# A change to a kernel

A Trainium2 kernel in Tile. Each change is traced through the code before it is run; then its result is given, and at the end why.

## The inputs

From the reference program:

~~~python
D_MODEL = 1024
BATCH = 1
SEQ = 1024
DEPTH = 1
N_MIXERS = 4
EPS = 1e-6
POOL_WINDOWS = (2, 4, 8, 16)
POOL_GROUP = D_MODEL // len(POOL_WINDOWS)
S5_GROUP = 16
S5_GROUPS = D_MODEL // S5_GROUP
S5_STATE = 64
S5_DT_MIN = 1e-3
S5_DT_MAX = 1e-1
LRU_WIDTH = D_MODEL
LRU_BLOCKS = 4
LRU_BLOCK = LRU_WIDTH // LRU_BLOCKS
LRU_CONV = 4
LRU_C = 8.0
SB_HEADS = 16
SB_HEAD_DIM = D_MODEL // SB_HEADS
SB_Q_BLOCK = 128
FFN_HIDDEN = 2816
FFN_CONV = 3
kernel_name = "interleaved_pool_s5_rglru_stickbreak_trunk"
~~~

The reference program's inputs, by name, type and shape:

~~~text
x: float32 [1, 1024, 1024]
norm_mix_g: float32 [1, 1024]
norm_ffn_g: float32 [1, 1024]
pool_w: float32 [1, 4, 256, 256]
pool_b: float32 [1, 1024]
pool_scale: float32 [1, 1024]
s5_lam_re: float32 [0, 64, 64]
s5_lam_im: float32 [0, 64, 64]
s5_log_dt: float32 [0, 64]
s5_b_re: float32 [0, 64, 64, 16]
s5_b_im: float32 [0, 64, 64, 16]
s5_c_re: float32 [0, 64, 16, 64]
s5_c_im: float32 [0, 64, 16, 64]
s5_d: float32 [0, 1024]
s5_w_out: float32 [0, 1024, 2048]
s5_b_out: float32 [0, 2048]
lru_w_in: float32 [0, 1024, 2048]
lru_conv_w: float32 [0, 4, 1024]
lru_conv_b: float32 [0, 1024]
lru_w_a: float32 [0, 4, 256, 256]
lru_b_a: float32 [0, 1024]
lru_w_x: float32 [0, 4, 256, 256]
lru_b_x: float32 [0, 1024]
lru_lam: float32 [0, 1024]
lru_w_out: float32 [0, 1024, 1024]
sb_w_qkv: float32 [0, 1024, 3072]
sb_q_g: float32 [0, 64]
sb_k_g: float32 [0, 64]
sb_w_o: float32 [0, 1024, 1024]
ffn_w_in: float32 [1, 1024, 5632]
ffn_conv_w: float32 [1, 3, 5632]
ffn_conv_b: float32 [1, 5632]
ffn_w_out: float32 [1, 2816, 1024]
~~~

## The kernel

This version passes the check below.

~~~python
from contextlib import ExitStack, nullcontext
import concourse.bass as bass
import concourse.tile as tile
from concourse import mybir
from concourse._compat import with_exitstack
F32 = mybir.dt.float32
F32R = mybir.dt.float32r
BF16 = mybir.dt.bfloat16
AF = mybir.ActivationFunctionType
ALU = mybir.AluOpType
PSUM = bass.MemoryType.PSUM
P = 128
S = 1024
D = 1024
F = 2816
NS = S // P
NK = D // P
NF = F // P
NG = 4
GRP = D // NG
WINDOWS = (2, 4, 8, 16)
HALO = 16
EPS = 1e-6
FOLD = 2 * D**0.5
CW, CB, GM = 0, 3 * 2 * NF, 4 * 2 * NF
GF = GM + NK
NPAR = GF + NK
WIDE = P + HALO
SHORT = P + HALO // 2
NSHORT = 2 * NG - 2
FAC = NG * WIDE // 2
ID = FAC + 2 * NG * HALO
BD = ID + P
NOPS_A = 3
XBUFS = 5
BY_DMA = 4
PAD = 24
NH = 512
HALVES = [slice(0, NH), slice(NH, D)]
NP2 = NF // 2
def woven(t):
    return t.rearrange("p (a b) -> p b a", a=2)
def apart(bank):
    return bank.rearrange("p (b a) -> p a b", a=2)
def halved(t, n=2):
    return t.rearrange("p (a b) -> p a b", a=n)
@with_exitstack
def trunk_kernel(ctx: ExitStack, tc: tile.TileContext, x, consts, par, rows, pool_w, w_in, w_out, out):
    nc = tc.nc
    const = ctx.enter_context(tc.tile_pool(name="const", bufs=1))
    dram = ctx.enter_context(tc.tile_pool(name="dram", bufs=1, space=bass.MemoryType.DRAM))
    ps_x = ctx.enter_context(tc.tile_pool(name="ps_x", bufs=2, space=PSUM))
    nop_a = ctx.enter_context(tc.tile_pool(name="nop_a", bufs=1))
    hls = ctx.enter_context(tc.tile_pool(name="hls", bufs=1))
    work = ctx.enter_context(tc.tile_pool(name="work", bufs=1, side="right"))
    mid = ExitStack()
    n2_pool = mid.enter_context(tc.tile_pool(name="n2_pool", bufs=1, side="right"))
    pre = ExitStack()
    pp = pre.enter_context(tc.tile_pool(name="pre", bufs=1))
    ps_p = pre.enter_context(tc.tile_pool(name="ps_p", bufs=3, space=PSUM))
    def bank2(name):
        return ps_p.tile([P, 2 * NH], F32, tag="ps", name=name)
    def raw_tile(name):
        return work.tile([P, 2, D], F32, tag="raw", name=name, bufs=2)
    def hl_tile(name):
        return hls.tile([P, 2, NH], F32R, tag="hl", name=name, bufs=7)
    def split(src, name, log=None):
        t = hl_tile(name)
        nc.scalar.activation(t[:, 0, :], src, AF.Copy)
        m = nc.vector.tensor_tensor(t[:, 1, :], src, t[:, 0, :].bitcast(F32), ALU.subtract)
        if log is not None:
            log.append(m.ins)
        return t
    xs = {}
    def load_x(j):
        if j < 2 or j >= 2 + XBUFS:
            xs[j] = hls.tile([P, D], F32, tag="hl", name=f"x{j}", bufs=7)
        else:
            xs[j] = pp.tile([P, D], F32, tag="x", name=f"x{j}", bufs=XBUFS)
        for cols in HALVES if j == 0 else [slice(0, D)]:
            nc.sync.dma_start(xs[j][:, cols], x[j * P : (j + 1) * P, cols])
    cst = pp.tile([P, BD], F32, tag="cst", name="cst")
    band = pp.tile([P, NG, WIDE], F32, tag="band", name="band")
    def affine(t, src, op, fill, base, pattern, step):
        nc.gpsimd.affine_select(out=t, in_=src, compare_op=op, fill=fill, base=base, pattern=pattern, channel_multiplier=step)
    rows_raw = raw_tile("rows_raw")
    scale = rows_raw[:, 0, :GRP]
    gain8 = rows_raw[:NK, 1, 2 * P : 3 * P]
    rows8, bias8 = (rows_raw[:NK, 1, i * NH : i * NH + 2 * P].rearrange("k (r p) -> k r p", p=P) for i in range(2))
    bias8 = bias8.bitcast(F32R)
    idle = work.tile([P, NH], BF16, tag="sum", name="idle", bufs=3)
    nc.gpsimd.memset(idle, 0.0)
    nc.vector.memset(scale, 0.0)
    eps_t = const.tile([P, 1], F32, tag="eps", name="eps_t")
    nc.vector.memset(eps_t, D * EPS)
    warm = pp.tile([P, 1], F32, tag="warm", name="warm")
    with tc.issue_after(nc.scalar.dma_start(scale[:NG, :], rows[0].rearrange("(g d) -> g d", d=GRP)).ins):
        nc.scalar.activation(warm, eps_t, AF.Sqrt)
    nc.gpsimd.dma_start(rows8, rows.rearrange("r (k p) -> k r p", p=P))
    pick = pp.tile([P, NG], F32, tag="pick", name="pick")
    nc.gpsimd.memset(pick, 0.0)
    affine(pick, pick, ALU.not_equal, 1.0, 0, [[1, NG]], -1)
    bias_hl = pp.tile([P, D], F32R, tag="bias_hl", name="bias_hl")
    nc.gpsimd.memset(bias_hl.bitcast(F32), 0.0)
    for g, w in enumerate(WINDOWS):
        m = band[:, g, :]
        nc.gpsimd.memset(m, FOLD / w)
        affine(m, m, ALU.is_ge, 0.0, 0, [[1, WIDE]], -1)
        affine(m, m, ALU.is_gt, 0.0, w, [[-1, WIDE]], 1)
        affine(m, m, ALU.not_equal, FOLD / w - FOLD, 0, [[1, WIDE]], -1)
    par_sb = const.tile([P, NPAR + PAD], F32, tag="par", name="par_sb")
    wp_raw = raw_tile("wp_raw").rearrange("p a (c d) -> p (a c) d", d=GRP)
    idle_ps = bank2("idle_ps")[:, :NH]
    def keep_warm(n):
        for _ in range(n):
            nc.tensor.matmul(idle_ps, idle[:, :P], idle, start=True, stop=True)
    keep_warm(7)
    load_x(0)
    nc.sync.dma_start(cst[:, :ID], consts[:, :ID])
    load_x(1)
    nc.sync.dma_start(par_sb[:, GM:NPAR], par[:, GM:])
    nc.sync.dma_start(cst[:, ID:], consts[:, ID:])
    for g in range(0, NG, 2):
        nc.sync.dma_start(wp_raw[:, 2 * g : 2 * g + 4, :], pool_w[g : g + 2].rearrange("g (k p) d -> p (g k) d", p=P))
    load_x(2)
    band0 = cst[:, :FAC].bitcast(BF16).rearrange("p (g s) -> p g s", s=WIDE)
    fac = cst[:, FAC:ID].rearrange("p (c t) -> p c t", t=HALO)
    ident = cst[:, ID:]
    marks = {}
    def rstd_of(src, name, halves=False):
        junk = pp.tile([P, D], BF16, tag="junk", name=f"junk_{name}")
        st = pp.tile([P, 8], F32, tag="st", name=f"st_{name}", bufs=8)
        part, first, ms, root, q, inv, half = (st[:, i : i + 1] for i in range(7))
        bias = eps_t
        if halves:
            bias = first
            nc.scalar.activation(junk[:, :NH], src[:, :NH], AF.Square, accum_out=half)
            nc.vector.tensor_scalar(first, half, D * EPS, None, op0=ALU.add)
            src, junk = src[:, NH:], junk[:, NH:]
        nc.scalar.activation(junk, src, AF.Square, accum_out=part)
        marks[name] = nc.scalar.activation(root, part, AF.Sqrt, bias=bias).ins
        nc.vector.tensor_scalar(ms, part, first if halves else D * EPS, None, op0=ALU.add)
        nc.vector.scalar_tensor_tensor(q, root, root, ms, op0=ALU.mult, op1=ALU.add)
        nc.vector.reciprocal(inv, q)
        return root, inv
    def normed(out, src, r):
        return nc.vector.tensor_scalar(out, src, r[0], r[1], op0=ALU.mult, op1=ALU.mult).ins
    bands, stats = {}, {}
    def mixer_norm(j):
        t = bands[j] = pp.tile([P, NG, WIDE], F32, tag="bandr", name=f"bandr{j}", bufs=2)
        for groups in [slice(0, 2), slice(2, 4)] if j == 0 else [slice(0, NG)]:
            marks[f"band{j}"] = normed(t[:, groups, :], (band if j else band0)[:, groups, :], stats[j])
    def slots(name):
        ps, last = bank2(name), ps_x.tile([P, NH], F32, tag="X", name=f"{name}x")
        return [
            halved(ps)[:, :, : NSHORT // 2 * SHORT].rearrange("p b (c t) -> p b c t", t=SHORT),
            last[:, : 2 * WIDE].rearrange("p (c t) -> p c t", t=WIDE),
        ]
    def parted(t, n):
        return t[:, :NSHORT, :n].rearrange("p (b c) t -> p b c t", b=2), t[:, NSHORT:, : min(2 * n, t.shape[2])]
    def windows(ps, src, weights, n):
        for c in range(NK):
            b, i = divmod(c, NSHORT // 2)
            o, cols = (ps[0][:, b, i], min(n, SHORT)) if c < NSHORT else (ps[1][:, c - NSHORT], n)
            m = nc.tensor.matmul(o[:, :cols], src[:, c * P : (c + 1) * P], weights[:, c // 2, :cols], start=True, stop=True)
        return m.ins
    ones = pp.tile([P, P], F32R, tag="ones", name="ones")
    nc.vector.memset(ones.bitcast(F32), 1.0)
    wps = pp.tile([P, 2 * NG, GRP], F32, tag="wps", name="wps")
    def scale_rows():
        ps = bank2("ps_scale")
        rows_b = [ps[:, g * GRP : (g + 1) * GRP] for g in range(NG)]
        for g in range(NG):
            marks["scale"] = nc.tensor.matmul(rows_b[g], pick[:, g : g + 1].to_broadcast([P, P]), scale, start=True, stop=True).ins
        return rows_b
    def mixer_weights(scale_b, chunks):
        for c in chunks:
            marks["wps"] = nc.vector.scalar_tensor_tensor(
                wps[:, c, :], scale_b[c // 2], par_sb[:, GM + c : GM + c + 1], wp_raw[:, c, :], op0=ALU.mult, op1=ALU.mult
            ).ins
    b8 = rows8[:, 1, :]
    bias_row = dram.tile([1, D], F32, tag="bias_row", name="bias_row")
    biased = {}
    def bias_spread():
        biased["tile"] = work.tile([P, D], F32, tag="ha", name="bias_b", bufs=1)
        nc.sync.dma_start(biased["tile"], bias_row.to_broadcast([P, D]))
    def bias_into(j):
        if j >= BY_DMA:
            biased[j] = nc.gpsimd.dma_start(xs[j], biased["tile"], accum_op=ALU.add).ins
    def pool_bias():
        marks["bias"] = nc.scalar.activation(bias8[:, 0, :], b8, AF.Copy).ins
        marks["bias_dve"] = nc.vector.tensor_tensor(bias8[:, 1, :], b8, bias8[:, 0, :].bitcast(F32), ALU.subtract).ins
        nc.gpsimd.dma_start(bias_row.rearrange("o (k p) -> (o k) p", p=P), b8)
        for l in range(2):
            m = nc.sync.dma_start(bias_hl[l : l + 1, :].bitcast(F32), bias8[:, l, :].bitcast(F32)).ins
        with tc.issue_after(m):
            for j in range(3, NS):
                load_x(j)
                if j == 4:
                    bias_spread()
            marks["loads"] = nc.sync.dma_start(par_sb[:, :GM], par[:, :GM]).ins
    def gain_rows():
        ps = ps_x.tile([P, NH], F32, tag="X", name="ps_gain")[:NK, :P]
        marks["gain_pe"] = nc.tensor.matmul(ps, par_sb[:, GF : GF + NK], ident, start=True, stop=True).ins
        marks["gain"] = nc.scalar.activation(
            gain8.rearrange("k (s a) -> k a s", a=2), ps.rearrange("k (a s) -> k a s", a=2), AF.Copy, scale=FOLD
        ).ins
        gain_row = dram.tile([1, D], F32, tag="gain_row", name="gain_row")
        nc.gpsimd.dma_start(gain_row.rearrange("o (k p) -> (o k) p", p=P), gain8)
        gain_b = pp.tile([P, D], F32, tag="gain_b", name="gain_b")
        marks["gain_load"] = nc.gpsimd.dma_start(gain_b, gain_row.to_broadcast([P, D])).ins
        return gain_b
    ds, gains = {}, []
    def mixer_window(j, ps=None):
        ps = slots(f"psd{j}") if ps is None else ps
        n = WIDE if j < NS - 1 else P
        marks[f"psd{j}"] = windows(ps, xs[j], bands.pop(j), n)
        dh = ds[j] = pp.tile([P, NK, WIDE], F32, tag="dh", name=f"dh{j}", bufs=2)
        if j == 0:
            more, op = fac, ALU.mult
        else:
            more, op = ds["halo"], ALU.add
        for o, m in zip(ps, parted(more, HALO if j == 0 else HALO // 2)):
            o = o[..., : m.shape[-1]]
            marks["first"] = nc.vector.tensor_tensor(o, o, m, op).ins
        for o, i in zip(parted(dh, min(n, SHORT)), ps):
            k = min(n, i.shape[-1])
            marks[f"dh{j}"] = nc.scalar.activation(o[..., :k], i[..., :k], AF.Copy).ins
        ds["halo"] = dh[:, :, P:]
    n2s = {}
    x1_dram = dram.tile([S, D], F32, tag="x1_dram", name="x1_dram")
    def mixer_out(j, stats=True):
        dh = ds.pop(j)
        ps = bank2(f"psy{j}")
        for c in range(NK):
            o = ps[:, c // 2 * GRP : (c // 2 + 1) * GRP]
            m = nc.tensor.matmul(
                o, dh[:, c, :P], wps[:, c, :], start=c % 4 == 0, stop=j >= BY_DMA and c % 4 == 3, skip_group_check=True
            )
        for h in range(0 if j >= BY_DMA else 2):
            cols = slice(h * NH, (h + 1) * NH)
            m = nc.tensor.matmul(ps[:, cols], ones, bias_hl[:, cols], start=False, stop=True, skip_group_check=True)
        marks[f"psy{j}"] = m.ins
        x1 = n2s[j] = xs.pop(j)
        marks[j] = nc.vector.tensor_tensor(x1, ps, x1, ALU.add).ins
        marks[f"x1_{j}"] = nc.sync.dma_start(x1_dram[j * P : (j + 1) * P, :], x1).ins
        if stats:
            mixer_out_stats(j)
    def mixer_out_stats(j):
        n2s[j] = (n2s[j], rstd_of(n2s[j], f"b{j}"))
    def ffn_norm(j):
        x1, r = n2s[j]
        n2 = n2s[j] = pp.tile([P, D], F32, tag="n2", name=f"n2_{j}", bufs=2)
        nc.vector.tensor_tensor(r[1], r[0], r[1], ALU.mult)
        marks[f"n{j}"] = nc.vector.scalar_tensor_tensor(n2, x1, r[1], gains[0], op0=ALU.mult, op1=ALU.mult).ins
    n2f = n2_pool.tile([P, NK, S], F32, tag="n2f", name="n2f")
    nops = {}
    def nop_tile(pool, name):
        return pool.tile([P, 2, 4, NH], F32R, tag="nop", name=name, bufs=NOPS_A if pool is nop_a else 7 - NOPS_A)
    for b in ("B11", "T1", "B21"):
        nops[b] = nop_tile(nop_a, b)
    def ffn_operand(j):
        n2 = n2s.pop(j)
        ps = bank2(f"pst{j}")
        for c in range(NK):
            nc.tensor.transpose(ps[:, c * P : (c + 1) * P], n2[:, c * P : (c + 1) * P], ident)
        ps3 = ps.rearrange("p (c a s) -> p c a s", c=NK, a=2)
        lo, hi = slice(0, 4), slice(4, 8)
        half, q = divmod(j, NS // 2)
        cols = slice(q * P // 2, (q + 1) * P // 2)
        here, first = (n2f[:, :, h * NH : (h + 1) * NH].rearrange("p c (a s) -> p c a s", a=2)[:, :, :, cols] for h in (half, 0))
        if half == 0:
            split_n(nops["B11"], ps3[:, lo], cols)
            split_n(nops["B21"], ps3[:, hi], cols)
            nc.scalar.activation(here, ps3, AF.Copy)
            return
        b11, b12, b22 = first[:, lo], ps3[:, lo], here[:, hi]
        nc.scalar.activation(b22, ps3[:, hi], AF.Copy)
        sub(b11, b11, b12)
        marks["T1"] = split_n(nops["T1"], b11, cols)
        sub(here[:, lo], b22, b12)
    def split_n(t, src, cols=None, ks=slice(None)):
        h, l = (t[:, i, ks] if cols is None else t[:, i].rearrange("p k (a s) -> p k a s", a=2)[:, :, :, cols] for i in range(2))
        hi = nc.scalar.activation(h, src, AF.Copy).ins
        return hi, nc.vector.tensor_tensor(l, src, h.bitcast(F32), ALU.subtract).ins
    order = [j + k * NP2 for j in range(NP2) for k in range(2)]
    raws, sums, aops = {}, {}, {}
    def load_in(n):
        raws[n] = raw_tile(f"win{n}")
        nc.sync.dma_start(raws[n], w_in[order[n]])
    def sub(out, a, b):
        nc.vector.tensor_tensor(out, a, b, ALU.subtract)
    def add(out, a, b):
        nc.vector.tensor_tensor(out, a, b, ALU.add)
    def tmp(name):
        return work.tile([P, NH], F32, tag="sum", name=name, bufs=3)
    def sums_in(n, *names):
        def more(out, a):
            nc.gpsimd.dma_start(out, a, accum_op=ALU.add)
        a11, a12, a21, a22 = (raws[n][:, i, k * NH : (k + 1) * NH] for i in range(2) for k in range(2))
        for name in names:
            if name == "load":
                s3 = sums[n, "S3"] = tmp(f"S3_{n}")
                with tc.issue_after(marks["loads" if n < 2 else f"x1_{NS - 1}"]):
                    nc.sync.dma_start(s3, w_in[order[n]][:, 0, :NH])
            elif name == "S3":
                more(sums[n, "S3"], a21)
            elif name == "S1":
                more(a21, a22)
            elif name == "S2":
                sums[n, "S2"] = a11
                more(a11, a21)
            else:
                sums[n, "S4"] = a12
                more(a12, a11)
    def prep_in(n, op):
        a11, a12, a21, a22 = (raws[n][:, i, k * NH : (k + 1) * NH] for i in range(2) for k in range(2))
        if op in ("S1", "S2") and (n, "S3") not in sums:
            s3 = sums[n, "S3"] = tmp(f"S3_{n}")
            add(s3, a11, a21)
            add(a21, a21, a22)
        if op in ("S2", "S4") and (n, "S2") not in sums:
            sums[n, "S2"] = a11
            add(a11, a21, a11)
        if op == "S4" and (n, "S4") not in sums:
            add(a12, a12, a11)
        if op == "S3":
            src = sums[n, "S3"]
        else:
            src = {"A11": a11, "A12": a12, "S1": a21, "A22": a22, "S2": a11, "S4": a12}[op]
        log = []
        aops[n, op] = split(src, f"{op}s_{n}", log)
        marks[op, n] = log[0]
        if op == "A22" and n + 2 < NF:
            load_in(n + 2)
            sums_in(n + 2, "load", "S3", "S1")
    def product(bank, a, b, opens):
        m = 0
        for k in range(4):
            ks = slice(k * P, (k + 1) * P)
            for i, l in ((0, 0), (0, 1), (1, 0)):
                nc.tensor.matmul(bank, a[:, i, ks], woven(b[:, l, k, :]), start=opens and m == 0, stop=m == 11, skip_group_check=not opens)
                m += 1
    STEPS = {
        "P1": ("A11", "B11", "X"), "P6": ("S2", "T2", "Y"), "P5": ("S1", "T1", "Z"), "P2": ("A12", "B21", "X"),
        "P7": ("S3", "T3", "Y"), "P3": ("S4", "B22", "Z"), "P4": ("A22", "T4", "Y"),
    }
    banks, hid = {}, {}
    def small(tag, name, bufs):
        return work.tile([P, NH], F32, tag=tag, name=name, bufs=bufs)
    def multiply(n, p):
        a, b, z = STEPS[p]
        opens = p in ("P1", "P6", "P5")
        if opens:
            pool = ps_x if z == "X" else ps_yz
            banks[n, z] = pool.tile([P, NH], F32, tag=z, name=f"{z}{n}")
        product(banks[n, z], aops.pop((n, a)), nops[b], opens)
    def step(n, p):
        a, b, z = STEPS[p]
        if (n, a) in aops:
            multiply(n, p)
        bank = banks[n, z]
        tt = nc.vector.tensor_tensor
        if p == "P1":
            hid[n, "q1"] = small("q1", f"q1_{n}", 2)
            nc.scalar.activation(hid[n, "q1"], bank, AF.Copy, scale=-1.0)
        elif p == "P2":
            hid[n, "a"] = work.tile([P, S], F32, tag="ha", name=f"ha{n}", bufs=1)
            nc.scalar.activation(hid[n, "a"][:, :NH], bank, AF.Copy)
        elif p == "P6":
            hid[n, "q2"] = tmp(f"q2_{n}") if n < 2 else late.tile([P, NH], F32, tag="q2", name=f"q2_{n}", bufs=2)
            marks[f"q2_{n}"] = tt(hid[n, "q2"], bank, hid[n, "q1"], ALU.subtract).ins
        elif p == "P5":
            hid[n, "r"] = left.tile([P, NH], F32, tag="r", name=f"r_{n}", bufs=2)
            tt(hid[n, "r"], hid[n, "q1"], bank, ALU.subtract)
        elif p == "P7":
            hid[n, "b"] = late.tile([P, S], F32, tag="hb", name=f"hb{n}", bufs=1)
            m = tt(hid[n, "b"][:, NH:], hid[n, "r"], bank, ALU.subtract).ins
            if n < 2:
                with tc.issue_after(m):
                    tt(hid[n, "a"][:, NH:], banks[n, "Z"], hid[n, "q2"], ALU.add)
                    for k in ((10, 11), (14,))[n]:
                        prep_event(k + LOOK)
        elif p == "P3":
            if n >= 2:
                tt(hid[n, "a"][:, NH:], bank, hid[n, "q2"], ALU.add)
        else:
            tt(hid[n, "b"][:, :NH], hid[n, "q1"], bank, ALU.subtract)
    def conv(src, f, kind):
        t = late.tile([P, S], F32, tag=kind, name=f"{kind}{f}", bufs=2)
        w = [par_sb[:, CW + 3 * f + i : CW + 3 * f + i + 1] for i in range(3)]
        nc.scalar.activation(t, src, AF.Identity, bias=par_sb[:, CB + f : CB + f + 1], scale=w[2])
        nc.vector.scalar_tensor_tensor(t[:, 1:], src[:, : S - 1], w[1], t[:, 1:], op0=ALU.mult, op1=ALU.add)
        nc.vector.scalar_tensor_tensor(t[:, 2:], src[:, : S - 2], w[0], t[:, 2:], op0=ALU.mult, op1=ALU.add)
        return t
    g_dram = [dram.tile([P, S], F32, tag=f"g{j}", name=f"g_dram{j}") for j in range(NF)]
    def gated(n):
        j = order[n]
        val = conv(hid[n, "a"], j, "val")
        gate = conv(hid[n, "b"], NF + j, "gate")
        nc.scalar.activation(gate, gate, AF.Silu)
        nc.vector.tensor_tensor(val, val, gate, ALU.mult)
        nc.sync.dma_start(g_dram[j], val)
    events = [(n, p) for p in ("P1", "P2") for n in range(2)]
    events += [(n, p) for p in ("P5", "P3") for n in range(2)] + [(n, p) for n, p in ((0, "P6"), (1, "P6"), (0, "P7"), (0, "P4"), (1, "P7"), (1, "P4"))]
    events += [(n, p) for n in range(2, NF) for p in STEPS]
    LOOK = 5
    def prep_event(k):
        if k < len(events):
            n, p = events[k]
            prep_in(n, STEPS[p][0])
    def event(k):
        if k >= 4 and k not in (9, 10, 11, 14):
            prep_event(k + LOOK)
        n, p = events[k]
        step(n, p)
        if p == "P4":
            gated(n)
    def stat(j):
        if j in xs and j not in stats:
            stats[j] = rstd_of(xs[j], f"a{j}", halves=j == 0)
    first = slots("psd0")
    scale_b = scale_rows()
    stat(0)
    mixer_norm(0)
    with tc.issue_after(marks["band0"]):
        nc.vector.tensor_tensor(b8, b8, rows8[:, 0, :], ALU.mult)
        stat(1)
    with tc.issue_after(marks["scale"]), tc.issue_after(marks["a1"]):
        mixer_window(0, first)
    with tc.issue_after(marks["first"]):
        mixer_norm(1)
    with tc.issue_after(marks["band1"]):
        mixer_weights(scale_b, range(1))
    with tc.issue_after(marks["dh0"]), tc.issue_after(marks["wps"]):
        pool_bias()
    with tc.issue_after(marks["bias_dve"]):
        mixer_weights(scale_b, range(1, 2 * NG))
    with tc.issue_after(marks["psd0"]), tc.issue_after(marks["bias"]):
        gains.append(gain_rows())
    with tc.issue_after(marks["gain"]), tc.issue_after(marks["wps"]):
        stat(2)
    with tc.issue_after(marks["gain_pe"]), tc.issue_after(marks["a2"]), tc.issue_after(marks["wps"]):
        mixer_window(1)
    with tc.issue_after(marks["first"]):
        mixer_norm(2)
    with tc.issue_after(marks["psd1"]), tc.issue_after(marks["band2"]), tc.issue_after(marks["dh1"]):
        mixer_out(0)
        stat(3)
    for j in range(2, NS + 4):
        if 2 < j < NS:
            mixer_norm(j)
        if j == 3:
            with tc.issue_after(marks["band3"]):
                ffn_norm(0)
        if 1 <= j - 1 < NS and j > 2:
            mixer_window(j - 1)
            bias_into(j - 1)
        if j == NS + 1:
            with tc.issue_after(marks[f"n{NS - 2}"]):
                prep_event(4)
        if 1 <= j - 2 < NS:
            with tc.issue_after(marks["S1", 0] if j == NS + 1 else marks[f"band{min(j, 4)}"]):
                mixer_out(j - 2)
        if 1 <= j - 2 < NS:
            ffn_norm(j - 2)
        if 0 <= j - 4 < NS:
            ffn_operand(j - 4)
        if j in (4, 6):
            load_in(j // 2 - 2)
            sums_in(j // 2 - 2, "load")
        if j == 4:
            sums_in(0, "S3")
        if j == 6:
            with tc.issue_after(biased[5]):
                sums_in(1, "S3")
                sums_in(0, "S1")
        if 6 <= j <= 8:
            with tc.issue_after(marks[j - 2]), tc.issue_after(marks[f"b{j - 3}"]):
                for k in {6: (0,), 7: (1, 2), 8: (3,)}[j]:
                    prep_event(k)
        if j == 7:
            with tc.issue_after(biased[6]):
                sums_in(0, "S2")
        if j == 8:
            with tc.issue_after(biased[7]):
                sums_in(1, "S1")
                sums_in(0, "S4")
                sums_in(1, "S2", "S4")
        if j in (8, 10, 11):
            event((8, 10, 11).index(j))
        stat(j + 1)
        stat(j + 2)
    pre.close()
    nop_b = ctx.enter_context(tc.tile_pool(name="nop_b", bufs=1))
    left = ctx.enter_context(tc.tile_pool(name="left", bufs=1))
    ps_yz = ctx.enter_context(tc.tile_pool(name="ps_yz", bufs=3, space=PSUM))
    for b in ("T2", "T3", "B22", "T4"):
        nops[b] = nop_tile(nop_b, b)
    for k in range(4, 4 + LOOK):
        if k != 4:
            with tc.issue_after(marks["T1"][1] if k == 8 else marks[NS - 1]), tc.issue_after(marks[f"b{NS - 1}"]):
                prep_event(k)
    s0, s1 = slice(0, NH), slice(NH, S)
    lo, hi = slice(0, 4), slice(4, 8)
    halves = [slice(0, 2), slice(2, 4)]
    t1, t3, b22, t4 = n2f[:, lo, s0], n2f[:, lo, s1], n2f[:, hi, s1], n2f[:, hi, s0]
    event(3)
    with tc.issue_after(marks["T1"][0]), tc.issue_after(marks["T1"][1]):
        event(4)
        for ks in halves:
            split_n(nops["B22"], b22[:, ks], ks=ks)
    event(5)
    event(6)
    for ks in halves:
        nc.vector.scalar_tensor_tensor(b22[:, ks], b22[:, ks], -1.0, t1[:, ks], op0=ALU.mult, op1=ALU.subtract)
        split_n(nops["T2"], b22[:, ks], ks=ks)
    event(7)
    prep_event(9 + LOOK)
    sums_in(2, "S2")
    event(8)
    for ks in halves:
        split_n(nops["T3"], t3[:, ks], ks=ks)
    event(9)
    for ks in halves:
        nc.vector.scalar_tensor_tensor(t4[:, ks], b22[:, ks], -1.0, t4[:, ks], op0=ALU.mult, op1=ALU.subtract)
        split_n(nops["T4"], t4[:, ks], ks=ks)
    mid.close()
    late_stack = ExitStack()
    late = late_stack.enter_context(tc.tile_pool(name="late", bufs=1, side="right"))
    event(10)
    multiply(2, "P1")
    for k in range(11, len(events)):
        event(k)
    late_stack.close()
    fin = ctx.enter_context(tc.tile_pool(name="fin", bufs=1, side="right"))
    free = []
    def take(name):
        if not free:
            take.n += 1
            if take.n <= 2:
                t = raw_tile(f"blk{take.n}").rearrange("p a (b s) -> p (a b) s", s=NH)
            elif take.n <= 9:
                pool = nop_a if take.n in (3, 5, 6) else nop_b
                t = pool.tile([P, 8, NH], F32, tag="nop", name=f"blk{take.n}", bufs=NOPS_A if pool is nop_a else 7 - NOPS_A)
            else:
                return work.tile([P, NH], F32, tag="q1", name=f"blk_{name}", bufs=2)
            free.extend(t[:, i, :] for i in range(t.shape[1]))
        return free.pop(0)
    take.n = 0
    s_half = (s0, s1)
    src = {
        "A11": lambda f: g_dram[f][:, s0], "A21": lambda f: g_dram[f][:, s1],
        "A12": lambda f: g_dram[f + NP2][:, s0], "A22": lambda f: g_dram[f + NP2][:, s1],
        "B11": lambda f: w_out[f * P : (f + 1) * P, s0], "B12": lambda f: w_out[f * P : (f + 1) * P, s1],
        "B21": lambda f: w_out[(f + NP2) * P : (f + NP2 + 1) * P, s0],
        "B22": lambda f: w_out[(f + NP2) * P : (f + NP2 + 1) * P, s1],
    }
    blk = {}
    def load_block(name, f):
        t = blk[name, f] = take(f"{name}_{f}")
        nc.sync.dma_start(t, src[name](f))
    streamed = {}
    def load_stream(name, f):
        load_stream.n += 1
        t = streamed[name, f] = fin.tile([P, NH], F32, tag="stream", name=f"{name}s_{f}", bufs=4) if load_stream.n % 3 else tmp(f"{name}s_{f}")
        nc.sync.dma_start(t, src[name](f))
    load_stream.n = 0
    def do_sum(name, f):
        a11, a21, a22, b11, b12, b22 = (blk.get((k, f)) for k in ("A11", "A21", "A22", "B11", "B12", "B22"))
        out, l, r, op = {
            "T1": (b11, b12, b11, sub), "S1": (a21, a21, a22, add), "S2": (a11, a21, a11, sub),
            "T2": (b11, b22, b11, sub), "T3": (b12, b22, b12, sub), "S3": (a21, a22, a11, sub),
        }[name]
        op(out, l, r)
    WHERE = {
        "P1": ("A11", "B11"), "P2": ("A12", "B21"), "P5": ("A21", "B11"), "P6": ("A11", "B11"),
        "P3": ("A12", "B22"), "P7": ("A21", "B12"), "P4": ("A22", "B21"),
    }
    def prep_out(p, f):
        l, r = (streamed.pop((k, f)) if k in ("A12", "B21") else blk[k, f] for k in WHERE[p])
        if p == "P3":
            sub(l, l, blk["A11", f])
        if p == "P4":
            sub(r, r, blk["B11", f])
        return split(l, f"oA{p}_{f}"), split(r, f"oB{p}_{f}", lasts)
    chains = {"P1": ("X", True), "P2": ("Y", True), "P5": ("X", True), "P6": ("Y", True), "P3": ("X", False), "P7": ("Y", False), "P4": ("X", True)}
    oevents = [(p, f) for p in chains for f in range(NP2)]
    obanks, oops, zs = {}, {}, {}
    def z_tile(name, i):
        return fin.tile([P, NH], F32, tag="z", name=f"{name}_{i}", bufs=12)
    chores, lasts, asked = [], [], {}
    def z_start(name, rows_, cols):
        def load(i):
            z = zs[name, i] = z_tile(name, i)
            r = rows_ * NH + i * P
            nc.sync.dma_start(z, x1_dram[r : r + P, s_half[cols]])
        def base(i):
            z = zs[name, i]
            add(z, z, zs["q1", i])
        chores.extend([(load, (0, 1)), (load, (2, 3))] + [(base, (i,)) for i in range(4)])
    def z_add(name, set_, rows_, cols, last, rest=None):
        banks_ = [obanks[set_, i] for i in range(4)]
        def go(i):
            parts = [(slice(0, NH // 2), banks_[i])]
            if rest is not None and i == 3:
                parts = [(slice(0, NH // 4), banks_[i][:, : NH // 2]), (slice(NH // 4, NH // 2), rest[:, : NH // 2])]
            for c, bank in parts:
                z = halved(zs[name, i])[:, :, c]
                add(z, apart(bank), z)
                if last:
                    r = rows_ * NH + i * P
                    nc.sync.dma_start(halved(out[r : r + P, s_half[cols]])[:, :, c], z)
        chores.extend((go, (i,)) for i in range(4))
    for f in range(NP2):
        load_block("A11", f)
        load_block("B11", f)
    todo = [("B12", f) for f in range(NP2)] + [(name, f) for f in range(NP2) for name in ("A21", "A22")] + [("B22", f) for f in range(NP2)]
    OLOOK, TAIL, STREAMS = 2, 3, 6
    SLOOK = OLOOK + STREAMS // 2 - 1
    NEEDS = {"P5": ("T1", "S1"), "P6": ("S2", "T2"), "P7": ("S3", "T3")}
    ahead = [(name, f) for name in ("T1", "S1", "S2", "T2", "T3", "S3") for f in range(NP2)]
    def earliest(name, f):
        place = {"T1": f, "S2": f, "T2": 2 * NP2 + f, "S3": 2 * NP2 + f}.get(name, 0) - OLOOK
        return max([place, SLOOK + 1] + [asked.get((k, f), len(oevents)) - SLOOK + 4 for k in {"T1": ("B12",), "S1": ("A21", "A22"), "T2": ("B22",), "T3": ("B22",)}.get(name, ())])
    for k in range(-SLOOK, len(oevents)):
        p, f = oevents[k + SLOOK] if k + SLOOK < len(oevents) else (None, 0)
        for _ in range({"P1": 2, "P2": 1, "P5": 1}.get(p, 0)):
            asked[todo[0]] = k + SLOOK
            load_block(*todo.pop(0))
        for name in {"P2": ("A12", "B21"), "P3": ("A12",), "P4": ("B21",)}.get(p, ()):
            load_stream(name, f)
        if k < -OLOOK:
            continue
        with tc.issue_after(lasts[-1]) if lasts else nullcontext():
            room = 4
            if k + OLOOK < len(oevents):
                e = oevents[k + OLOOK]
                for name in NEEDS.get(e[0], ()):
                    if (name, e[1]) in ahead:
                        do_sum(name, e[1])
                        ahead.remove((name, e[1]))
                        room -= 1
                oops[e] = prep_out(*e)
                room -= 2 + (e[0] in ("P3", "P4"))
            if k < 0:
                continue
            p, f = oevents[k]
            if chores and f:
                do, args = chores.pop(0)
                with tc.issue_after(lasts[-1]) if p == "P4" and f > 6 else nullcontext():
                    for i in args:
                        do(i)
                room -= 1
            while room > 0 and ahead and k >= earliest(*ahead[0]):
                do_sum(*ahead.pop(0))
                room -= 1
        set_, opens = chains[p]
        if f == 0 and opens:
            for i in range(4):
                tag = ("XXYY" if set_ == "X" else "YZZZ")[i]
                pool = ps_x if tag == "X" else ps_yz
                obanks[set_, i] = pool.tile([P, NH], F32, tag=tag, name=f"o{p}{i}")
        if k >= len(oevents) - TAIL:
            if f < NP2 - 1:
                continue
            rest = ps_yz.tile([P, NH], F32, tag="Z", name="rest")
            second = slice(NH // 2, NH)
            z = halved(zs["z21", 3])[:, :, NH // 4 :]
            add(z, apart(obanks[set_, 3][:, second]), z)
            steps = [(i, g, slice(0, NH), obanks[set_, i]) for i in range(3) for g in range(NP2 - TAIL, NP2)]
            steps += [(3, g, c, t[:, : NH // 2]) for c, t in ((slice(0, NH // 2), obanks[set_, 3]), (second, rest)) for g in range(NP2 - TAIL, NP2)]
        else:
            steps = [(i, f, slice(0, NH), obanks[set_, i]) for i in range(4)]
        for i, g, c, bank in steps:
            a, b = oops[p, g]
            alone = opens and (p, i) != ("P4", 3)
            for m, (u, v) in enumerate(((0, 0), (0, 1), (1, 0))):
                first = g == (NP2 - TAIL if c.start else 0) and m == 0
                nc.tensor.matmul(
                    bank, a[:, u, i * P : (i + 1) * P], woven(b[:, v, :])[:, c.start // 2 : c.stop // 2, :],
                    start=opens and first, stop=g == NP2 - 1 and m == 2, skip_group_check=not alone,
                )
        if f == NP2 - 1:
            if p == "P1":
                for i in range(4):
                    zs["q1", i] = z_tile("q1", i)
                    nc.scalar.activation(halved(zs["q1", i]), apart(obanks["X", i]), AF.Copy)
                z_start("z11", 0, 0)
            elif p == "P2":
                z_add("z11", "Y", 0, 0, True)
                z_start("z22", 1, 1)
            elif p == "P5":
                z_add("z22", "X", 1, 1, False)
                z_start("z12", 0, 1)
            elif p == "P6":
                z_add("z12", "Y", 0, 1, False)
            elif p == "P3":
                z_add("z12", "X", 0, 1, True)
                z_start("z21", 1, 0)
            elif p == "P7":
                z_add("z22", "Y", 1, 1, True)
                z_add("z21", "Y", 1, 0, False)
            else:
                z_add("z21", "X", 1, 0, True, rest)
                while chores:
                    do, args = chores.pop(0)
                    for i in args:
                        do(i)
def constants():
    import numpy as np
    r, t, h = np.arange(P)[:, None], np.arange(WIDE), np.arange(HALO)
    fac = [np.tile(w / np.minimum(h + 1, w), (P, 2)) for w in WINDOWS]
    inside = [(r > t - w) & (r <= t) for w in WINDOWS]
    first = [(m - np.eye(P, WIDE) * np.minimum(t + 1, w)) / w * FOLD for m, w in zip(inside, WINDOWS)]
    def packed(blocks):
        bits = np.concatenate(blocks, axis=1).astype(np.float32).view(np.uint32)
        assert not (bits & 0xFFFF).any()
        return np.ascontiguousarray((bits >> 16).astype(np.uint16)).view(np.float32)
    turn = np.eye(P).reshape(P, P // 2, 2).transpose(0, 2, 1).reshape(P, P)
    blocks = [packed(first)] + fac + [turn]
    return np.concatenate([b.astype(np.float32) for b in blocks], axis=1)
def kernel(**inputs):
    import numpy as _np
    import concourse.bacc as _bacc
    import concourse.tile as _tile
    from concourse import mybir as _mybir
    from concourse.bass_utils import run_bass_kernel_spmd as _run
    a = {k: _np.asarray(v) for k, v in inputs.items()}
    columns = lambda v, n: v.reshape(n, P).T
    conv_w = a["ffn_conv_w"][0].reshape(3, 2 * NF, P).transpose(2, 1, 0).reshape(P, 3 * 2 * NF)
    arrays = {
        "x": a["x"][0],
        "consts": constants(),
        "par": _np.concatenate(
            [conv_w, columns(a["ffn_conv_b"][0], 2 * NF), columns(a["norm_mix_g"][0], NK), columns(a["norm_ffn_g"][0], NK)], axis=1
        ),
        "rows": _np.stack([a["pool_scale"][0], a["pool_b"][0]]),
        "pool_w": a["pool_w"][0],
        "w_in": a["ffn_w_in"][0].reshape(NK, P, 2, NF, P).transpose(3, 1, 2, 0, 4).reshape(NF, P, 2, D),
        "w_out": a["ffn_w_out"][0],
    }
    arrays = {f"in_{k}_dram": _np.ascontiguousarray(v) for k, v in arrays.items()}
    nc = _bacc.Bacc("TRN2", target_bir_lowering=False, num_devices=1)
    args = [
        nc.dram_tensor(k, v.shape, _mybir.dt.from_np(v.dtype), kind="ExternalInput").ap() for k, v in arrays.items()
    ]
    args.append(nc.dram_tensor("out_0_dram", (S, D), F32, kind="ExternalOutput").ap())
    with _tile.TileContext(nc) as tc:
        trunk_kernel(tc, *args)
    r = _run(nc, [arrays], core_ids=[0])
    return r.results[0]["out_0_dram"].reshape(1, S, D)
~~~

## The check

Each version is built for the chip and then run in the instruction-level simulator with its race detector on. The run must end, and the outputs must be finite and agree with the reference within bounds. A version can fail by a data race, a semaphore race, a deadlock, NaN or inf, wrong values, a read of memory that it has not written, or a refusal by the build. The simulator fills memory that was never written with NaN and refuses most reads of bytes that still belong to an earlier tile. Tile gives a tile its slot at its first write; tiles of one tag take their slots in the order in which the code first writes them, while other ready work may be reordered; a deadlock over slots is found when the kernel is built.

## Change 1, to the kernel above

~~~diff
--- before.py
+++ after.py
@@ -275,7 +275,7 @@
             nc.scalar.activation(here, ps3, AF.Copy)
             return
         b11, b12, b22 = first[:, lo], ps3[:, lo], here[:, hi]
-        nc.scalar.activation(b22, ps3[:, hi], AF.Copy)
+        marks["turned"] = nc.scalar.activation(b22, ps3[:, hi], AF.Copy).ins
         sub(b11, b11, b12)
         marks["T1"] = split_n(nops["T1"], b11, cols)
         sub(here[:, lo], b22, b12)
@@ -377,7 +377,7 @@
             hid[n, "b"] = late.tile([P, S], F32, tag="hb", name=f"hb{n}", bufs=1)
             m = tt(hid[n, "b"][:, NH:], hid[n, "r"], bank, ALU.subtract).ins
             if n < 2:
-                with tc.issue_after(m):
+                with tc.issue_after(m), tc.issue_after(marks["q2_1"]):
                     tt(hid[n, "a"][:, NH:], banks[n, "Z"], hid[n, "q2"], ALU.add)
                     for k in ((10, 11), (14,))[n]:
                         prep_event(k + LOOK)
@@ -465,7 +465,8 @@
         if 1 <= j - 2 < NS:
             ffn_norm(j - 2)
         if 0 <= j - 4 < NS:
-            ffn_operand(j - 4)
+            with tc.issue_after(marks[f"n{NS - 1}" if j == NS + 2 else f"n{max(j - 4, 0)}"]):
+                ffn_operand(j - 4)
         if j in (4, 6):
             load_in(j // 2 - 2)
             sums_in(j // 2 - 2, "load")
@@ -499,7 +500,7 @@
         nops[b] = nop_tile(nop_b, b)
     for k in range(4, 4 + LOOK):
         if k != 4:
-            with tc.issue_after(marks["T1"][1] if k == 8 else marks[NS - 1]), tc.issue_after(marks[f"b{NS - 1}"]):
+            with tc.issue_after(marks["T1"][1] if k > 6 else marks[f"n{NS - 1}"]), tc.issue_after(marks["turned" if k > 6 else f"b{NS - 1}"]):
                 prep_event(k)
     s0, s1 = slice(0, NH), slice(NH, S)
     lo, hi = slice(0, 4), slice(4, 8)
@@ -517,7 +518,6 @@
         split_n(nops["T2"], b22[:, ks], ks=ks)
     event(7)
     prep_event(9 + LOOK)
-    sums_in(2, "S2")
     event(8)
     for ks in halves:
         split_n(nops["T3"], t3[:, ks], ks=ks)
~~~

### Trace

1. The hunks in order.
 - `marks["turned"]` names the ScalarE copy into `b22` for j of 4 to 7.
 - In `step`, for P7 with n < 2, the block with the q2 reader and the preps gains `tc.issue_after(marks["q2_1"])` (VectorE; tags `sum`, `hl`).
 - `ffn_operand(j - 4)` is wrapped in an edge on a VectorE norm.
 - The preps of events 5 to 8 get other edges.
 - `sums_in(2, "S2")`, a GpSimd accumulating DMA from a21 into a11 of `raws[2]`, is removed.

2. Do the names exist before use? `turned` is set in `ffn_operand(4..7)`, and the loop ends at j=11, which runs `ffn_operand(7)`, before the k = 5..8 loop. `n7` is set by `ffn_norm(7)` at j=9; its use at j=10 (NS+2) comes later. For j=4..9 and 11 the name is `n{j-4}`, already set. For j < 4 the guard skips the block. `q2_1` is set in event 9. All resolve.

3. Can the `ffn_operand` edges form a cycle? At j=10, the VectorE work of `ffn_operand(6)` follows `n7`. The `n7` tile uses tag `n2` with bufs=2, so it needs n2_5 released, by the transposes of `ffn_operand(5)` at j=9. Those are not gated on `n7`. No cycle there.

4. The prep loop: k=5,6 go after `n7` and `b7`; k=7,8 after `T1`'s subtract and `turned`. All are earlier in code, and `event(3)` and event 4 follow. `hl` tiles for 7 and 8 are first written after those of 5 and 6. Nothing in the operand path uses an `hl` tile, so it closes.

5. Who now forms S2 of n=2? `prep_in(2, "S2")` finds `(2, "S2")` absent, so VectorE runs `add(a11, a21, a11)`. a21 already holds a21+a22 from the S1 accumulate, and A11 of n=2 was split by `prep_event(14)` earlier. Same value; the writer moves to VectorE, in SBUF and float32. Values hold.

6. Event indices. 0-3: P1(0), P1(1), P2(0), P2(1). 4-7: P5(0), P5(1), P3(0), P3(1). 8: P6(0). 9: P6(1). 10: P7(0). 11: P4(0). 12: P7(1). 13: P4(1). Hence `q2_1` is event 9, and the first gated block is event 10.

7. Where does `q2_1` get its memory? `tmp(f"q2_{n}") if n < 2` is tag `sum`, `bufs=3`. First writes of that tag in code order:
 - `idle`, `S3_0`, `S3_1`;
 - `S3_2`: event(6) calls `prep_event(11)`, A22 of n=0, whose `sums_in(2, "load", ...)` makes it;
 - `S3_3`: event(8) calls `prep_event(13)`, A22 of n=1, before its own step;
 - `q2_0`: step of event 8;
 - `q2_1`: step of event 9.
 Three slots hold `S3_2`, `S3_3` and `q2_0` once the first three are released. `idle` ends with `keep_warm`; `S3_0` and `S3_1` are split by preps 10 and 12, in events 5 and 7. So `q2_1` needs one of those later three released.

8. Can `q2_0` be released first? Its only reader is `tt(hid[n, "a"][:, NH:], banks[n, "Z"], hid[n, "q2"], ALU.add)` in event 10. Before the change it followed only `m`, which needs r_0 and bank Y0 and not `q2_1`, so the scheduler could put it ahead of `q2_1`. Now `tc.issue_after(marks["q2_1"])` forces it behind `q2_1`. Both are VectorE, so the edge applies.

9. Can `S3_2` be released instead? Its last reader is prep 18 (S3 of n=2), traced in event 13. Its `hl` tile is first written after those of preps 15 and 16, which sit in the gated block. Prep 15 is S2 of n=2, whose `add` on VectorE is now behind `q2_1`, and the ScalarE copy that first writes its `hl` tile reads that sum. So prep 18 cannot get its tile, and `S3_2` stays held.

10. `S3_3`? Its reader is S3 of n=3, a still later `hl` tile. Also held. Does another slot exist? `load_stream`'s uses of the tag come after every event, so none frees one.

11. The cycle: `q2_1` waits for a `sum` slot; the slot waits for the reader of `q2_0` (or preps behind prep 15); those wait for `q2_1`. Timing does not enter, since the edge is in code and the tag order is fixed. The other hunks look harmless. The forecast is that the builder's slot allocation finds no ready instruction and reports a deadlock, before any value is computed.

Verdict before the run: it deadlocks (chance of passing: 4 in 100).

### Result

The version deadlocked.

~~~text
DeadlockException: Deadlock detected!
Tile blk3_3814 (needed by I-3816, InstDMACopy from kernel.py::562) is waiting for a slot of tag 'nop' of pool 'nop_a' (bufs=3); all of that tag's slots are held by B11_152, B21_154, T1_153.
Tile ha1_817 (needed by I-818, InstActivation from kernel.py::369) is waiting for a slot of tag 'ha' of pool 'work' (bufs=1); all of that tag's slots are held by ha0_776.
Tile q2_1_945 (needed by I-946, InstTensorTensor from kernel.py::372) is waiting for a slot of tag 'sum' of pool 'work' (bufs=3); all of that tag's slots are held by S3_2_864, S3_3_909, q2_0_926.
Tile win4_1070 (needed by I-1071, InstDMACopy from kernel.py::290) is waiting for a slot of tag 'raw' of pool 'work' (bufs=2); all of that tag's slots are held by win2_862, win3_907.
Tile blk4_3823 (needed by I-3825, InstDMACopy from kernel.py::562) is waiting for a slot of tag 'nop' of pool 'nop_b' (bufs=4); all of that tag's slots are held by B22_791, T2_789, T3_790, T4_792.
If the tiles on a line above must be live at the same time, raise bufs= for their tag or give some of them another tag.
  line 749, in kernel: with _tile.TileContext(nc) as tc:
~~~

## Trying a fix

Steps 7, 8 and 11 found it: `q2_1_945` lacks a `sum` slot (`bufs=3`) beside `S3_2_864`, `S3_3_909` and `q2_0_926`. Only the reader of `q2_0` must escape the new edge; the preps, which the edge can still order, stay behind `q2_1`.

~~~diff
--- before.py
+++ after.py
@@ -378,8 +378,9 @@
             m = tt(hid[n, "b"][:, NH:], hid[n, "r"], bank, ALU.subtract).ins
             if n < 2:
-                with tc.issue_after(m), tc.issue_after(marks["q2_1"]):
+                with tc.issue_after(m):
                     tt(hid[n, "a"][:, NH:], banks[n, "Z"], hid[n, "q2"], ALU.add)
-                    for k in ((10, 11), (14,))[n]:
-                        prep_event(k + LOOK)
+                    with tc.issue_after(marks["q2_1"]):
+                        for k in ((10, 11), (14,))[n]:
+                            prep_event(k + LOOK)
         elif p == "P3":
             if n >= 2:
~~~

The reader of `q2_0` again follows only `m`, so its slot can pass to `q2_1`; preps 15 and 16 then follow. `q2_1` needs bank Y1 and `q1_1`, neither made by those preps. `ha0` can also finish and free `ha1`. No tile or byte is added. The remaining risk is a second cycle over `hl`, or a fault in the other hunks that the deadlock hid; both look unlikely. Chance of passing: 89 in 100.

The patched version passed the check.

The run confirms that freeing the reader of `q2_0` from the edge ends the deadlock, and that no second fault shows in the check. It does not prove the other hunks one by one, and the patched version was not run on a chip. The patch cures the fault and gives up only the edge from `q2_1` to the adds; the preps keep it. A fourth `sum` slot is another place, untested for space.

## Why change 1 failed

By the slot rules a tile takes its slot at its first write, and a slot comes free only after the last use of the tile that holds it. When every slot is taken, issue edges from that first write must therefore leave the last use of at least one holder free; here the readers of all three holders came to stand behind `q2_1`. In the passing kernel the add's only issue edge was from `m`, and neither `m` nor the operands of the add need `q2_1`, so it could run and free a slot first.

On a chip. The build stops while the instructions are being ordered, so no program exists and nothing reaches a chip.

The trace in hindsight. Step 8 decided it: the new edge puts the only reader of `q2_0` behind the first write of `q2_1`. Steps 7, 9 and 10 hold as well, since the message names the three holders that step 7 listed.

Step 4's "Nothing in the operand path uses an `hl` tile" holds for `ffn_operand` itself, but `n7`, which now gates `ffn_operand(6)`, reads x7, and `load_x` takes x7 from tag `hl`. That is harmless, since `n7` precedes the preps of events 5 to 8 in the code and needs none of them.

The patched version keeps the other hunks and passes, which bears out steps 2 to 5 for the check with the hunks taken together.

To carry over. When an issue edge is added from the first write of a tile to later work, list the holders of that tile's tag at that point. If they take every slot, check that the last use of at least one holder, with everything that use needs, stays free of the edge.
